# A change to a kernel

A Trainium2 kernel in raw Bass. Each change is traced through the code before it is run; then its result is given, and at the end why.

## The inputs

From the reference program:

~~~python
D_MODEL = 1024
BATCH = 1
SEQ = 512
DEPTH = 2
DEC_BATCH = 8
DEC_SEQ = 8
PAST_LEN = 2048
PAGE_SIZE = 128
N_HEADS = D_MODEL // 64
QK_NOPE = 64
QK_ROPE = 32
V_HEAD = 64
KV_LORA = D_MODEL // 4
Q_LORA = 3 * D_MODEL // 4
LATENT = KV_LORA + QK_ROPE
ROPE_THETA = 10000.0
ATTN_SCALE = (QK_NOPE + QK_ROPE) ** -0.5
Q_BLOCK = 128
D_POOL = D_MODEL
POOL_WINDOWS = (2, 4, 8, 16)
N_POOL_GROUPS = 4
POOL_GW = D_POOL // N_POOL_GROUPS
POOL_CTX = 15
D_FF = ((8 * D_MODEL // 3 + 127) // 128) * 128
CONV_W = 3
N_IN = Q_LORA + KV_LORA + QK_ROPE + D_POOL + 2 * D_MODEL
EPS = 1e-6
kernel_name = 'hybrid_pool_mla_convffn_decoder_step'
_drawn_inputs = setup_inputs
def setup_inputs(seed: int = 0) -> dict:
    key = jax.random.key(seed)
    ks = iter(list(jax.random.split(key, 32)))
    def nrm(shape, scale=1.0):
        return jax.random.normal(next(ks), shape, jnp.float32) * scale
    def gain(shape):
        return 1.0 + nrm(shape, 0.01)
    n_pages = PAST_LEN // PAGE_SIZE
    n_used = DEC_BATCH * n_pages
    n_phys = n_used + n_used // 4
    return {
        'x_prompt': nrm((BATCH, SEQ, D_MODEL)),
        'x_sample': nrm((DEC_BATCH, DEC_SEQ, D_MODEL)),
        'cache_latent': nrm((DEPTH, n_phys, PAGE_SIZE, LATENT)),
        'state_pool': nrm((DEPTH, DEC_BATCH, POOL_CTX, D_POOL)),
        'state_conv': nrm((DEPTH, DEC_BATCH, CONV_W - 1, 2 * D_FF)),
        'page_table': jax.random.permutation(next(ks), n_phys)[:n_used].reshape(DEC_BATCH, n_pages).astype(jnp.int32),
        'c_prompt': nrm((BATCH, D_MODEL)),
        'c_sample': nrm((DEC_BATCH, D_MODEL)),
        'w_ada': nrm((DEPTH, D_MODEL, 6 * D_MODEL), 0.5 * D_MODEL ** -0.5),
        'b_ada': nrm((DEPTH, 6 * D_MODEL), 0.01),
        'g_attn': gain((DEPTH, D_MODEL)),
        'w_in': nrm((DEPTH, D_MODEL, N_IN), D_MODEL ** -0.5),
        'g_q': gain((DEPTH, Q_LORA)),
        'w_uq': nrm((DEPTH, Q_LORA, N_HEADS * (QK_NOPE + QK_ROPE)), Q_LORA ** -0.5),
        'g_kv': gain((DEPTH, KV_LORA)),
        'w_uk': nrm((DEPTH, KV_LORA, N_HEADS, QK_NOPE), KV_LORA ** -0.5),
        'w_uv': nrm((DEPTH, KV_LORA, N_HEADS, V_HEAD), KV_LORA ** -0.5),
        'w_pool': nrm((DEPTH, N_POOL_GROUPS, POOL_GW, POOL_GW), POOL_GW ** -0.5),
        'pool_scale': gain((DEPTH, D_POOL)),
        'w_out': nrm((DEPTH, D_MODEL, D_MODEL), D_MODEL ** -0.5),
        'g_ffn': gain((DEPTH, D_MODEL)),
        'w_up': nrm((DEPTH, D_MODEL, 2 * D_FF), D_MODEL ** -0.5),
        'w_conv': nrm((DEPTH, CONV_W, 2 * D_FF), CONV_W ** -0.5),
        'b_conv': nrm((DEPTH, 2 * D_FF), 0.01),
        'w_down': nrm((DEPTH, D_FF, D_MODEL), D_FF ** -0.5),
        'g_final': gain((D_MODEL,)),
    }
def setup_inputs(seed=0):
    import zlib
    import numpy as np
    out = dict(_drawn_inputs(seed))
    spreads = {}
    factors = {'cache_latent': 4.098,
     'b_ada': 3.213,
     'g_attn': 5.98,
     'g_q': 27.622,
     'g_kv': 27.04,
     'pool_scale': 24.2,
     'g_ffn': 19.848,
     'b_conv': 22.733,
     'g_final': 30.28}
    for name, (base, spread) in spreads.items():
        noise = np.random.default_rng([zlib.crc32(name.encode()), seed]).standard_normal(out[name].shape)
        drawn = base * np.exp(spread * noise) if base else spread * noise
        out[name] = jnp.asarray(drawn.astype(out[name].dtype))
    for name, factor in factors.items():
        out[name] = (out[name] * factor).astype(out[name].dtype)
    return out
~~~

## The kernel

This version passes the check below. Parts that the changes do not touch are left out, as marked.

~~~python
import numpy as np
import concourse.bass as bass
from concourse import mybir
F32 = mybir.dt.float32
F32R = mybir.dt.float32r
I32 = mybir.dt.int32
ALU = mybir.AluOpType
ACT = mybir.ActivationFunctionType
AX = mybir.AxisListType
D = 1024
DEPTH = 2
TP, NB, NS = 512, 8, 8
TS = NB * NS
T = TP + TS
HT = T // 2
PAST, PAGE = 2048, 128
NPG = PAST // PAGE
NH, DN, DR, DV = 16, 64, 32, 64
# ... lines 19 to 22 left out
CTX = 15
DF = 2816
EPS = 1e-6
KD, KQ, KF = D // 128, QL // 128, DF // 128
# ... lines 27 to 31 left out
NC = 1 + NB
# ... lines 33 to 39 left out
P_GA, P_GF, P_PS, P_BA, P_GQ, P_GK, P_ALL = 0, 8, 16, 24, 72, 78, 80
class Signal:
    def __init__(self, sem, per_layer, ahead=0):
        self.sem, self.per_layer, self.ahead = sem, per_layer, ahead
    def at(self, l, k):
        return l * self.per_layer + (k + self.ahead)
def build(nc, A, O):
# ... lines 47 to 58 left out
    ident = keep("ident", [128, 128])
    ident_r = keep("ident_r", [128, 128], F32R)
    ones = keep("ones", [128, 128])
    causal = keep("causal", [128, 128])
    causal_s = keep("causal_s", [128, 2 * TS - NS])
    ramp = keep("ramp", [128, 4, 16])
    par = keep("par", [128, P_ALL])
    convp = keep("convp", [128, 2, 2 * 2 * KF])
    conv_prev = keep("conv_prev", [128, 2 * NB, 2 * KF])
# ... lines 68 to 70 left out
    cond = keep("cond", [128, KD, 32])
    g_fin = keep("g_fin", [128, KD])
    eps = keep("eps", [128, 1])
    softm = keep("softm", [128, 48])
    tab = keep("tab", [1, NB * NPG], I32)
# ... lines 76 to 78 left out
    tmp = keep("tmp", [128, 2, T])
    arena = place[0]
    def at(name, shape, off, dt=F32):
        return nc.alloc_sbuf_tensor_at(name, shape, dt, offset=off)
    B = T * 4
# ... lines 84 to 113 left out
    xs = at("xs", [128, KD, TS], cq_at + 4 * B)
# ... lines 115 to 127 left out
    rows = at("rows", [128, 17, 128], q_at)
    pool_prev = at("pool_prev", [128, NB * CTX, KD], q_at + 17 * 512)
# ... lines 130 to 165 left out
    rows_next = at("rows_next", [128, 17, 128], arena + 2 * KD * B + 2 * KF * B)
    conv_rows = at("conv_rows", [126, 7, 128], arena)
    rows_in = at("rows_in", [128, 5, D], arena)
    c_rows = at("c_rows", [NC, D], arena + 20480)
    gf_rows = at("gf_rows", [KD, 128], arena + 28672)
    yT = at("yT", [128, KD, T], arena)
    y_rows = at("y_rows", [128, 2, D], arena + KD * B)
    PS = nc.alloc_psum_tensor("PS", [128, 8, 512], F32)
    def signal(name, per_layer=0, ahead=0):
        return Signal(nc.alloc_semaphore(name), per_layer, ahead)
# ... lines 176 to 187 left out
    N_TILE = dict(qkv=10, u=8, uq=12, pool=8, g=16, uk=8, uv=4, out=8, up=44, down=8)
# ... lines 189 to 200 stand in the diff
    ada_ev, ada_T, mod_ev = signal("ada_ev", 6, 2), signal("ada_T", 6), signal("mod_ev", 6)
    cond_zero = signal("cond_zero")
    sq, sq_used = signal("sq", 2 * KD), signal("sq_used", 2 * KD, 2)
    ssum, ssum_p, root = signal("ssum", 4), signal("ssum_p", 4), signal("root", 4)
# ... lines 205 to 227 left out
    act_hi_done, act_ready = signal("act_hi_done", KF), signal("act_ready", KF, 1)
# ... lines 229 to 235 stand in the diff
        if n < 2 * KD:
# ... lines 237 to 239 left out
        return PS[:, 2 * (j % 2):2 * (j % 2) + 2, 0:HT]
# ... lines 241 to 259 stand in the diff
                    dst, landed, _ = ada_slot(l, n)
                    sp.dma_start(dst, A["w_ada"][l, 128 * k:128 * k + 128, D * r:D * r + D]).then_inc(landed.sem, 16)
                def ring_load(n):
# ... lines 263 to 266 left out
                    conditioning(l, n)
# ... lines 268 to 277 stand in the diff
                    for r, (name, n) in zip((P_GA, P_GF, P_PS, P_BA, P_GQ, P_GK), (("g_attn", 8), ("g_ffn", 8), ("pool_scale", 8), ("b_ada", 48), ("g_q", 6), ("g_kv", 2))):
                        sp.dma_start(rows[r:r + n, 0, :], A[name][bass.ds(l, 1)].rearrange("a (n p) -> (a n) p", p=128)).then_inc(par_in.sem, 16)
                    wc = A["w_conv"][bass.ds(l, 1)].rearrange("a c (n p) -> (a c n) p", p=128)
# ... lines 281 to 302 stand in the diff
                    ring_load(2 * KD + 2 * u - 3)
                def u_unit(f):
                    unit(l, U_U + f, f % 2, raw[:, f % 2].rearrange("p (k n) -> p k n", k=8),
                         A["w_in"][l, :, C_U + 128 * f:C_U + 128 * f + 128].rearrange("(k p) n -> p k n", p=128))
# ... lines 307 to 316 left out
                with sp.Fori(0, 4) as i:
                    for s in range(2):
                        dst = raw[:, s, 0:768].rearrange("p (k h n) -> p k h n", k=KQ, h=2)
# ... lines 320 to 323 left out
                with sp.Fori(0, 2) as i:
                    for s in range(2):
                        dst = raw[:, s, 0:768].rearrange("p (k h n) -> p k h n", k=KQ, h=4)
# ... lines 327 to 339 left out
                for w, u0 in ((A["w_uk"], U_UK), (A["w_uv"], U_UV)):
                    for s in range(2):
                        unit(l, u0 + s, s, raw[:, s].rearrange("p (k n) -> p k n", k=2),
                             w[bass.ds(l, 1)].rearrange("a (k p) h n -> p (a k) (h n)", p=128)[:, :, 512 * s:512 * s + 512])
                wo = A["w_out"]
                def keys_of(b):
# ... lines 346 to 351 stand in the diff
                sp.wait_ge(k_asm.sem, k_asm.at(l, NH))
# ... lines 353 to 356 left out
                sp.dma_start(wuv[:], A["w_uv"][bass.ds(l, 1)].rearrange("a (k p) h n -> p (a k) (h n)", p=128)).then_inc(wuv_in.sem, 16)
# ... lines 358 to 372 left out
                for w in range(24):
# ... lines 374 to 383 left out
                    if l + 1 < DEPTH and 2 <= w < 2 + 2 * KD:
# ... lines 385 to 389 left out
                        conditioning(l + 1, n)
                    if l + 1 < DEPTH and w == 4:
# ... lines 392 to 397 stand in the diff
                pieces = loads_before(u + 4) - loads_before(u + 2) if not isinstance(i, int) else 0
                act.wait_ge(loaded[slot].sem, 16 * (l * LOADS + loads_before(u + 2) + pieces * i))
                act.wait_ge(unit_used.sem, unit_used.at(l, u + 2 * i - 1))
                nc.scalar.activation(whi[:, slot, 0:width(u)], raw[:, slot, 0:width(u)], ACT.Copy).then_inc(hi_ready.sem, 1)
# ... lines 402 to 424 stand in the diff
            def token_root(l, k):
                act.wait_ge(ssum_p.sem, ssum_p.at(l, k + 1))
                nc.scalar.activation(softm[:, 0:5], PS[:, 6, 384:389], ACT.Sqrt, bias=eps[:, 0:1], scale=1.0 / D).then_inc(root.sem, 1)
            def high_parts(l, k, shift):
                for f in range(KD):
                    act.wait_ge(scaled.sem, scaled.at(l, KD * k + f + 1))
                    nc.scalar.activation(h_hi[:, f, 0:TP], xn[:, f % 4, 0:TP], ACT.Identity, bias=mod[:, shift + f, 0:1], scale=1.0).then_inc(affine.sem, 1)
                    if f == 3:
                        act.wait_ge(scaled_s.sem, scaled_s.at(l, k + 1))
                        nc.scalar.activation(h_hi[:, :, TP:T], xs[:], ACT.Copy).then_inc(affine_s.sem, 1)
# ... lines 435 to 444 left out
            def tile_of(t, f):
                return two(t[:, bass.ds(f, 1), :].rearrange("p a b -> p (a b)"))
            for l in range(DEPTH):
                def conditioned_rows(l, r, dst):
                    act.wait_ge(ada_used.sem, ada_used.at(l, KD * r + KD))
# ... lines 450 to 480 stand in the diff
                def to_ckv(f, s):
                    nc.scalar.activation(tile_of(ckv, f), bank_pair(s), ACT.Copy).then_inc(free["qkv"].sem, 1)
                def tile(u, evac, f):
                    act.wait_ge(unit_used.sem, unit_used.at(l, u + 1))
                    hi(l, u + 2, 0, u % 2)
# ... lines 486 to 491 stand in the diff
                act.wait_ge(kr_p.sem, kr_p.at(l, 1))
# ... lines 493 to 569 left out
                for c in range(KC):
                    for g in range(2):
                        last = nc.scalar.activation(qlat[:, c].rearrange("p b (h g) s -> p g h b s", g=2)[:, g],
# ... lines 573 to 584 left out
                def latent_output(b):
                    act.wait_ge(so_T.sem, so_T.at(l, b + 1))
                    for c in range(KC):
                        last = nc.scalar.activation(olatT[:, c, :, b, :], PS[:, 7, 256 + 128 * c:384 + 128 * c].rearrange("p (h s) -> p h s", h=NH), ACT.Copy)
# ... lines 589 to 629 left out
                def up_tile(j, s):
# ... lines 631 to 643 left out
                    prev = conv_prev[:, :, bass.ds(f, 1)].rearrange("p (b r) o -> p b (r o)", b=NB)
# ... lines 645 to 675 left out
                def down_squares(m):
                    act.wait_ge(x_down.sem, x_down.at(l, m + 1))
                    act.wait_ge(sq_used.sem, sq_used.at(l + 1, m - 1))
                    nc.scalar.activation(tmp[:, m % 2, :], x[:, m, :], ACT.Square).then_inc(sq.sem, 1)
                for w in range(22):
                    hi(l, U_DOWN + 2 + w, 0, w % 2)
                    if w == 1:
                        state_rows()
# ... lines 684 to 695 stand in the diff
                if n < 4:
# ... lines 697 to 701 left out
            act.wait_ge(lat_out.sem, lat_out.at(DEPTH, 0))
            act.wait_ge(last_out.sem, last_out.at(DEPTH, 0))
        @block.gpsimd
        def _(pool):
            pool.sem_inc(lo_ready.sem, 2)
# ... lines 707 to 739 left out
        def _(dve):
# ... lines 741 to 753 left out
            def add_squares(l, k, f, s):
                if not (isinstance(f, int) and f == 0):
                    v.drain()
                dve.wait_ge(sq.sem, sq.at(l, f + (KD * k + 1)))
                if isinstance(f, int) and f == 0:
                    v.tensor_copy(sumsq[:], tmp[:, s, :]).then_inc(sq_used.sem, 1)
                else:
                    v.tensor_tensor(sumsq[:], sumsq[:], tmp[:, s, :], ALU.add).then_inc(sq_used.sem, 1)
            def sum_squares(l):
                add_squares(l, 0, 0, 0)
                add_squares(l, 0, 1, 1)
                with dve.Fori(1, KD // 2 - 1) as i:
                    add_squares(l, 0, 2 * i, 0)
                    add_squares(l, 0, 2 * i + 1, 1)
                add_squares(l, 0, KD - 2, 0)
# ... lines 769 to 777 stand in the diff
                    c = 128 * n
                    w = min(128, T - c)
                    v.tensor_scalar(diag[:, c:c + w], ident[:, 128 - w:128], softm[:, 5 + n:6 + n], None, ALU.mult).then_inc(diag_set.sem, 1)
            def normalise(l, k, gain, shift):
                def samples(ap):
                    return ap.rearrange("p f (b s) -> p f b s", b=NB)
                def each(ap):
                    return ap.unsqueeze(3).broadcast_to([128, KD, NB, NS])
                def scale_tile(f):
                    v.scalar_tensor_tensor(xn[:, f % 4, 0:TP], x[:, f, 0:TP], gain[:, f, 0:1], PS[:, 7, :], ALU.mult, ALU.mult).then_inc(scaled.sem, 1)
# ... lines 788 to 809 stand in the diff
            def residual(l, phase, gate, u0, units, m, s):
                dve.wait_ge(unit_used.sem, unit_used.at(l, u0 + units * (m + 1)))
                xm = flat(x[:, bass.ds(m, 1), :])
                g = mod[:, bass.ds(m + gate, 1), :].rearrange("p a b -> p (a b)")
# ... lines 814 to 819 left out
            for l in range(DEPTH):
                if l == 0:
                    sum_squares(0)
                def modulation(l, r, biased=True):
                    dve.wait_ge(ada_T.sem, ada_T.at(l, r + 1))
# ... lines 825 to 831 stand in the diff
                            last = v.tensor_copy(vector[:, :, c, :], turned[:, :, 0:NC])
                    last.then_inc(mod_ev.sem, 1)
                def first_gain(l):
                    v.drain()
                    dve.wait_ge(par_ev.sem, par_ev.at(l, 1))
# ... lines 837 to 841 left out
                if l == 0:
                    modulation(l, 0, biased=False)
# ... lines 844 to 849 stand in the diff
                    o = US + b * (CTX + NS)
                    v.tensor_copy(uext[:, :, o:o + CTX], pool_prev[:, b * CTX:(b + 1) * CTX, :].rearrange("p r f -> p f r"))
                def latent_squares(src, n, dst, s0):
# ... lines 853 to 866 left out
                for g in range(1, 4):
                    v.drain()
                    last = v.tensor_tensor(two(krope[:]), PS[32 * g:32 * g + 32, 0:2, 0:HT], two(krope[:]), ALU.add)
# ... lines 870 to 876 stand in the diff
                v.tensor_tensor(tmp[0:DR, 1, :], tmp[0:DR, 1, :], rope[0:DR, 1, :], ALU.mult)
                v.tensor_tensor(krope[:], krope[:], rope[0:DR, 0, :], ALU.mult)
                v.drain()
                v.tensor_tensor(krope[:], krope[:], tmp[0:DR, 1, :], ALU.add)
                modulation(l, 3)
                dve.wait_ge(root.sem, root.at(l, 2))
# ... lines 883 to 911 left out
                def window_mean(g):
                    u = uext[:, 2 * g:2 * g + 2, :]
                    src, d = u, 1
                    for n in range(g + 1):
                        dst = win if (g - n) % 2 == 0 else win2[g]
                        v.tensor_tensor(dst[:, :, 2 * d - 1:], src[:, :, 2 * d - 1:], src[:, :, d - 1:UE - d], ALU.add)
                        v.drain()
                        src, d = dst, 2 * d
# ... lines 920 to 933 left out
# ... lines 934 to 940 stand in the diff
                    v.tensor_scalar(two(uext[:, m, 0:T]), PS[:, b:b + 2, 0:HT], par[:, P_PS + m:P_PS + m + 1], None, ALU.mult).then_inc(free["pool"].sem, 1)
                def gated_tile(m):
                    dve.wait_ge(free["g"].sem, free["g"].at(l, GATE_ORDER.index(("a", m)) + 1))
                    v.tensor_tensor(uext[:, m, 0:T], uext[:, m, 0:T], gate_a[:, m % 2, :], ALU.mult).then_inc(gated.sem, 1)
# ... lines 945 to 995 left out
                for h in range(NH):
# ... lines 997 to 1000 left out
                    if h == 3:
                        for j in range(1, 4):
                            last = v.tensor_copy(qrs[32 * j:32 * j + 32], qrs[0:DR])
# ... lines 1004 to 1114 left out
                for m in range(KD):
# ... lines 1116 to 1125 left out
                    if l + 1 == DEPTH:
                        if m == 0:
                            dve.wait_ge(cl_out.sem, cl_out.at(l, 14 * 16))
                        v.tensor_scalar(yT[:, m, :], x[:, m, :], g_fin[:, m:m + 1], None, ALU.mult).then_inc(fin_norm.sem, 1)
# ... lines 1130 to 1132 left out
            for n in range(5):
                dve.wait_ge(fin_T.sem, n + 1)
# ... lines 1135 to 1137 left out
                v.tensor_scalar(y_rows[:, n % 2, :].rearrange("p (a b) -> p a b", a=2), PS[:, b:b + 2, :], softm[:, 5 + n:6 + n], None, ALU.mult).then_inc(fin_ev.sem, 1)
        @block.tensor
        def _(pe):
            mm = nc.tensor.matmul
# ... lines 1142 to 1159 stand in the diff
            def weights(part, slot, k, m):
                return part[:, slot, m * k:m * k + m]
            def products(slot, nk, xh, xl, k0, j, first=True, last=True, m=128):
# ... lines 1163 to 1176 left out
            def first_two(l, u0, tile_ready, tiles_before, samples_ready=None):
# ... lines 1178 to 1197 left out
                    r = half_products(1, k, 1)
# ... lines 1199 to 1205 stand in the diff
                    r = mm(PS[:, 6 + half, 0:HT], ones[:], src[:, half * HT:half * HT + HT], start=True, stop=True)
                r.then_inc(ssum_p.sem, 1)
            def token_sums(l, k):
# ... lines 1209 to 1213 left out
                pe.wait_ge(sq.sem, sq.at(l, tiles))
# ... lines 1215 to 1219 left out
            def spread_inverse(l, k):
                for i, n in enumerate((4, 0, 1, 2, 3)):
                    c = 128 * n
                    pe.wait_ge(diag_set.sem, diag_set.at(l, 5 * k + i + 1))
                    out = PS[:, 7, c:c + 128] if n < 4 else PS[:, 6, 256:256 + TS]
                    mm(out, ones[:], diag[:, c:min(c + 128, T)], start=True, stop=True).then_inc(rinv_p.sem, 1)
            for l in range(DEPTH):
                def ada_step(l, n):
                    r, k = divmod(n, KD)
                    src, landed, count = ada_slot(l, n)
                    if k == 0:
                        pe.wait_ge(ada_ev.sem, ada_ev.at(l, r - 1))
                    pe.wait_ge(landed.sem, landed.at(l, 16 * count))
                    for j in range(4):
                        o = mm(PS[32 * j:32 * j + 32, 4 + r % 2, 0:256], cond[:, k, :], src[:, 256 * j:256 * j + 256],
                               start=k == 0, stop=k == KD - 1)
                    o.then_inc(ada_used.sem, 1)
                def ada_turn(l, r, src):
                    pe.wait_ge(ada_ev.sem, ada_ev.at(l, r + 1))
# ... lines 1239 to 1284 stand in the diff
                pe.wait_ge(free["qkv"].sem, free["qkv"].at(l, 7))
                pe.wait_ge(kr_in.sem, kr_in.at(l, 16))
                for r in range(2):
                    for o in (h_hi, h_lo):
                        for half in range(2):
                            for g in range(4):
                                k = 4 * r + g
                                last = mm(PS[32 * g:32 * g + 32, half, 0:HT], kr_raw[:, DR * k:DR * k + DR], o[:, k, half * HT:half * HT + HT].bitcast(F32),
                                          start=(r == 0 and o is h_hi), stop=(r == 1 and o is h_lo))
                last.then_inc(kr_p.sem, 1)
                ada_pair(6)
                ada_pair(7)
                for f in range(KD):
# ... lines 1298 to 1311 stand in the diff
                        pe.wait_ge(mod_ev.sem, mod_ev.at(l, 4))
                        over_partitions(l, sumsq, 1)
                    if f == 4:
                        pe.wait_ge(root.sem, root.at(l, 2))
                        over_partitions(l, kv_sum[:, 0, :], 2)
                ada_turn(l, 5, ada_rows)
                pe.wait_ge(root.sem, root.at(l, 3))
                pe.wait_ge(ckvn.sem, ckvn.at(l, 1))
                pe.wait_ge(mod_ev.sem, mod_ev.at(l, 6))
                for n in range(5):
# ... lines 1322 to 1328 stand in the diff
                pe.wait_ge(lat_ev.sem, lat_ev.at(l, 5))
# ... lines 1330 to 1581 left out
                for m in range(KD):
# ... lines 1583 to 1585 left out
                    for c in range(3):
# ... lines 1587 to 1592 left out
                        products(w % 2, min(8, KF - 8 * c), act_hi, act_lo, 8 * c, m % 2, first=c == 0, last=c == 2).then_inc(unit_used.sem, 1)
                        if l + 1 < DEPTH:
                            if w == 2:
                                pe.wait_ge(cl_ev.sem, cl_ev.at(l, 1))
                            if 2 <= w < 2 + 2 * KD:
                                ada_step(l + 1, w - 2)
# ... lines 1599 to 1605 stand in the diff
                b = (4, 0, 2)[n % 3]
                if n >= 3:
                    pe.wait_ge(fin_ev.sem, n - 2)
                for f in range(KD):
                    if n == 0:
                        pe.wait_ge(fin_norm.sem, f + 1)
                    o = 128 * (f % 4)
                    r = turn(PS[:, b + f // 4, o:o + 128], yT[:, f, c:c + 128], 128)
                r.then_inc(fin_T.sem, 1)
# ... lines 1615 to 1620 left out
def constants():
# ... lines 1622 to 1628 left out
    ramp = np.ones((4, 16), np.float32)
    for g, w in enumerate(WINDOWS):
        ramp[g, :15] = w / np.minimum(np.arange(15) + 1.0, w)
    return {
# ... lines 1633 to 1637 left out
        "ramp": np.tile(ramp.reshape(1, 64), (128, 1)).astype(np.float32),
        "rope": np.ascontiguousarray(rope.reshape(128, 2 * T)).astype(np.float32),
    }
def kernel(**inputs):
# ... lines 1642 to 1644 left out
    arrays, A, O = {}, {}, {}
# ... lines 1646 to 1649 left out
    for name, a in arrays.items():
        A[name.removeprefix("t_")] = nc.dram_tensor(name, a.shape, mybir.dt.from_np(a.dtype), kind="ExternalInput").ap()
    for name, shape in _OUT:
        O[name] = nc.dram_tensor("o_" + name, shape, F32, kind="ExternalOutput").ap()
# ... lines 1654 to 1656 left out
~~~

## The check

Each version is built for the chip and then run in the instruction-level simulator with its race detector on. The run must end, and the outputs must be finite and agree with the reference within bounds. A version can fail by a data race, a semaphore race, a deadlock, NaN or inf, wrong values, a read of memory that it has not written, or a refusal by the build. The simulator fills memory that was never written with NaN and refuses most reads of bytes that still belong to an earlier tile. The race detector takes semaphore waits and drains, with what follows from them, as order. Queue order serves between TensorE's matmuls and transposes, except in the row-tile case below; on another engine it does not order a compute instruction's write after an earlier compute instruction's read, whatever the distance. It also counts as data races, when nothing orders them, two engines on one PSUM bank and 32-partition quadrant, reads included; two matmuls from different row tiles of one tiling mode into one bank and quadrant; and two Pool instructions in which different Q7 cores both read or both write the same 16 partitions, the cores being counted from each operand's start partition. A wait on an engine's compute instruction covers its earlier compute instructions. Most reads of SBUF or PSUM bytes last written under another tensor's name are refused, padding included.

## Change 1, to the kernel above

~~~diff
--- before.py
+++ after.py
@@ -189,12 +189,14 @@
     full = {k: signal(f"full_{k}", N_TILE[k]) for k in ("pool", "uk", "uv")}
     free = {k: signal(f"free_{k}", n, 2) for k, n in N_TILE.items()}
     const_in, x_in, tab_in = signal("const_in"), signal("x_in"), signal("tab_in")
+    ident_in, cond_in, cond_T = signal("ident_in"), signal("cond_in"), signal("cond_T")
     eps_set, start_T, start_ev = signal("eps_set"), signal("start_T"), signal("start_ev")
     cond_ready = signal("cond_ready")
-    fin_norm, fin_T, fin_ev, fin_rinv = signal("fin_norm"), signal("fin_T"), signal("fin_ev"), signal("fin_rinv")
+    fin_norm, fin_T, fin_ev = signal("fin_norm"), signal("fin_T"), signal("fin_ev")
     y_out = [signal("y_out0"), signal("y_out1")]
-    PAR_LOADS = 13
-    par_in, rope_in = signal("par_in", 16 * PAR_LOADS), signal("rope_in", 16)
+    PAR_LOADS, STATE_LOADS = 9, 4
+    par_in, state_in, rope_in = signal("par_in", 16 * PAR_LOADS), signal("state_in", 16 * STATE_LOADS), signal("rope_in", 16)
+    state_T, state_ev = signal("state_T", 1), signal("state_ev", 1)
     par_T, par_ev, prev_T, prev_ev = signal("par_T", 1), signal("par_ev", 1), signal("prev_T", 1), signal("prev_ev", 1)
     ada_in = [signal(f"ada_in{s}", 16 if s < 16 else 16 * 8) for s in range(20)]
     ada_used = signal("ada_used", ADA)
@@ -229,7 +231,7 @@
     cl_T, cl_ev = signal("cl_T", 1), signal("cl_ev", 1)
     cl_out = signal("cl_out", 14 * 16)
     x_new, x_down = signal("x_new", 1, 1), signal("x_down", KD)
-    passed = [nc.alloc_semaphore(f"passed_{e}") for e in ("sp", "act", "dve", "pe", "pool")]
+    passed = [nc.alloc_semaphore(f"passed_{e}") for e in ("act", "dve", "pe")]
     def two(ap):
         return ap.rearrange("p (a b) -> p a b", a=2)
     def ada_slot(l, n):
@@ -241,19 +243,21 @@
     with nc.Block() as block:
         @block.sync
         def _(sp):
+            for dst, src in ((ident, "ident"), (ones, "ones")):
+                sp.dma_start(dst[:], A[src]).then_inc(ident_in.sem, 16)
+            sp.dma_start(c_rows[0:1, :], A["c_prompt"]).then_inc(cond_in.sem, 16)
+            sp.dma_start(c_rows[1:NC, :], A["c_sample"]).then_inc(cond_in.sem, 16)
+            sp.dma_start(gf_rows[:], A["g_final"].rearrange("(n p) -> n p", p=128)).then_inc(cond_in.sem, 16)
             sp.dma_start(rows_in[:, 0:4, :], A["x_prompt"][0].rearrange("(n p) d -> p n d", p=128)).then_inc(x_in.sem, 16)
             sp.dma_start(rows_in[0:TS, 4, :], A["x_sample"].rearrange("b s d -> (b s) d")).then_inc(x_in.sem, 16)
-            for dst, src in ((ident, "ident"), (ones, "ones"), (causal, "causal"), (causal_s, "causal_s")):
-                sp.dma_start(dst[:], A[src]).then_inc(const_in.sem, 16)
-            sp.dma_start(ramp[:].rearrange("p a b -> p (a b)"), A["ramp"]).then_inc(const_in.sem, 16)
-            sp.dma_start(c_rows[0:1, :], A["c_prompt"]).then_inc(const_in.sem, 16)
-            sp.dma_start(c_rows[1:NC, :], A["c_sample"]).then_inc(const_in.sem, 16)
-            sp.dma_start(gf_rows[:], A["g_final"].rearrange("(n p) -> n p", p=128)).then_inc(const_in.sem, 16)
-            sp.dma_start(tab[:], A["page_table"].rearrange("b n -> (b n)").rearrange("(o n) -> o n", o=1)).then_inc(tab_in.sem, 16)
+            def constants_in():
+                for dst, src in ((causal, "causal"), (causal_s, "causal_s")):
+                    sp.dma_start(dst[:], A[src]).then_inc(const_in.sem, 16)
+                sp.dma_start(ramp[:].rearrange("p a b -> p (a b)"), A["ramp"]).then_inc(const_in.sem, 16)
+                sp.dma_start(tab[:], A["page_table"].rearrange("b n -> (b n)").rearrange("(o n) -> o n", o=1)).then_inc(tab_in.sem, 16)
             def unit(l, u, slot, dst, src):
                 sp.wait_ge(lo_ready.sem, lo_ready.at(l, u - 1))
                 sp.dma_start(dst, src).then_inc(loaded[slot].sem, 16)
-            sp.wait_ge(tab_in.sem, 16)
             for l in range(DEPTH):
                 def conditioning(l, n):
                     r, k = divmod(n, KD)
@@ -268,10 +272,7 @@
                 def cq_unit(u):
                     unit(l, u, u % 2, raw[:, u % 2].rearrange("p (k n) -> p k n", k=8),
                          A["w_in"][l, :, 128 * u:128 * u + 128].rearrange("(k p) n -> p k n", p=128))
-                if l == 0:
-                    for n in range(2 * KD):
-                        conditioning(l, n)
-                else:
+                if l > 0:
                     cq_unit(0)
                     cq_unit(1)
                 def parameters(l, rows):
@@ -281,22 +282,26 @@
                     sp.dma_start(rows[0:88, 1, :], wc[0:88]).then_inc(par_in.sem, 16)
                     sp.dma_start(rows[0:44, 2, :], wc[88:132]).then_inc(par_in.sem, 16)
                     sp.dma_start(rows[44:88, 2, :], A["b_conv"][bass.ds(l, 1)].rearrange("a (n p) -> (a n) p", p=128)).then_inc(par_in.sem, 16)
+                def states(l, rows):
                     scv = A["state_conv"][bass.ds(l, 1)].rearrange("a b r (n p) -> (a b r n) p", p=128)
-                    sp.dma_start(rows[:, 3:8, :], scv[0:640].rearrange("(c r) p -> r c p", r=128)).then_inc(par_in.sem, 16)
-                    sp.dma_start(rows[0:64, 8, :], scv[640:704]).then_inc(par_in.sem, 16)
+                    sp.dma_start(rows[:, 3:8, :], scv[0:640].rearrange("(c r) p -> r c p", r=128)).then_inc(state_in.sem, 16)
+                    sp.dma_start(rows[0:64, 8, :], scv[640:704]).then_inc(state_in.sem, 16)
                     spl = A["state_pool"][bass.ds(l, 1)].rearrange("a b r (n p) -> (a b r n) p", p=128)
-                    sp.dma_start(rows[:, 9:16, :], spl[0:896].rearrange("(c r) p -> r c p", r=128)).then_inc(par_in.sem, 16)
-                    sp.dma_start(rows[0:64, 16, :], spl[896:960]).then_inc(par_in.sem, 16)
+                    sp.dma_start(rows[:, 9:16, :], spl[0:896].rearrange("(c r) p -> r c p", r=128)).then_inc(state_in.sem, 16)
+                    sp.dma_start(rows[0:64, 16, :], spl[896:960]).then_inc(state_in.sem, 16)
                 if l == 0:
                     parameters(0, rows)
+                    for n in range(2 * KD):
+                        conditioning(l, n)
+                        if n in (9, 12):
+                            cq_unit(n // 12)
+                    states(0, rows)
+                    constants_in()
                 else:
                     sp.wait_ge(x_new.sem, x_new.at(l, 0))
                     sp.wait_ge(prev_T.sem, prev_T.at(l, 1))
                 sp.dma_start(rope[:].rearrange("p a b -> p (a b)"), A["rope"]).then_inc(rope_in.sem, 16)
                 sp.dma_start(kr_raw[:].rearrange("p (k n) -> p k n", k=KD), A["w_in"][l, :, C_KR:C_KR + DR].rearrange("(k p) n -> p k n", p=128)).then_inc(kr_in.sem, 16)
-                if l == 0:
-                    cq_unit(0)
-                    cq_unit(1)
                 for u in range(2, U_U):
                     cq_unit(u)
                     ring_load(2 * KD + 2 * u - 4)
@@ -346,6 +351,8 @@
                     for j in range(NPG):
                         page = sp.value_load(tab[0:1, b * NPG + j:b * NPG + j + 1], min_val=0, max_val=A["cache_latent"].shape[1] - 1)
                         sp.dma_start(pages[b % 3][:, j, :], A["cache_latent"][l, bass.ds(page, 1)].rearrange("b k c -> (b k) c")).then_inc(pages_in[b % 3][j // 4].sem, 16)
+                if l == 0:
+                    sp.wait_ge(tab_in.sem, 16)
                 sp.wait_ge(unit_used.sem, unit_used.at(l, U_OUT))
                 keys_of(0)
                 sp.wait_ge(qlat_p.sem, qlat_p.at(l, 1))
@@ -392,6 +399,7 @@
                         sp.wait_ge(act_ready.sem, act_ready.at(l, KF))
                         sp.wait_ge(cl_T.sem, cl_T.at(l, 1))
                         parameters(l + 1, rows_next)
+                        states(l + 1, rows_next)
         @block.scalar
         def _(act):
             def hi(l, u, i, slot):
@@ -402,23 +410,25 @@
             for phase in ("qkv", "u", "uq", "g", "uk", "uv", "up"):
                 act.sem_inc(free[phase].sem, 2)
             act.sem_inc(ada_ev.sem, 2)
+            act.wait_ge(cond_T.sem, 1)
+            act.wait_ge(cond_zero.sem, 1)
+            nc.scalar.activation(cond[:, :, 0:NC], PS[:, 4, 0:KD * NC].rearrange("p (a b) -> p a b", a=KD), ACT.Copy)
+            nc.scalar.activation(g_fin[:], PS[:, 4, 128:128 + KD], ACT.Copy)
+            nc.scalar.activation(ident_r[:], ident[:], ACT.Copy)
+            nc.scalar.drain().then_inc(cond_ready.sem, 1)
+            def first_square(f):
+                act.wait_ge(start_ev.sem, f + 1)
+                act.wait_ge(sq_used.sem, sq_used.at(0, f - 1))
+                nc.scalar.activation(tmp[:, f % 2, :], x[:, f, :], ACT.Square).then_inc(sq.sem, 1)
             for f in range(KD):
                 act.wait_ge(start_T.sem, f + 1)
                 b = 2 * (f % 2)
                 nc.scalar.activation(x[:, f, 0:TP], PS[:, b, 0:TP], ACT.Copy)
                 nc.scalar.activation(x[:, f, TP:T], PS[:, b + 1, 0:TS], ACT.Copy).then_inc(start_ev.sem, 1)
-            act.wait_ge(start_T.sem, KD + 1)
-            act.wait_ge(cond_zero.sem, 1)
-            nc.scalar.activation(cond[:, :, 0:NC], PS[:, 4, 0:KD * NC].rearrange("p (a b) -> p a b", a=KD), ACT.Copy)
-            nc.scalar.activation(g_fin[:], PS[:, 4, 128:128 + KD], ACT.Copy)
-            nc.scalar.activation(ident_r[:], ident[:], ACT.Copy)
-            nc.scalar.drain().then_inc(cond_ready.sem, 1)
+                if f > 0:
+                    first_square(f - 1)
+            first_square(KD - 1)
             act.wait_ge(eps_set.sem, 1)
-            def norm_squares(l):
-                with act.Fori(0, KD // 2) as i:
-                    for s in range(2):
-                        act.wait_ge(sq_used.sem, sq_used.at(l, 2 * i + s - 1))
-                        nc.scalar.activation(tmp[:, s, :], x[:, bass.ds(2 * i + s, 1), :].rearrange("p a b -> p (a b)"), ACT.Square).then_inc(sq.sem, 1)
             def root_of(l, k, n):
                 act.wait_ge(ssum_p.sem, ssum_p.at(l, k + 1))
                 nc.scalar.activation(two(kv_sum[:, 1, :] if k == 2 else rinv[:]), PS[:, 6:8, 0:HT], ACT.Sqrt, bias=eps[:, 0:1], scale=1.0 / n).then_inc(root.sem, 1)
@@ -450,31 +460,30 @@
                     if r > 0 or l > 0:
                         act.wait_ge(ada_T.sem, ada_T.at(l, r))
                     nc.scalar.activation(dst[:], PS[:, 4 + r % 2, 0:256], ACT.Copy).then_inc(ada_ev.sem, 1)
+                def parameter_columns(l, a):
+                    act.wait_ge(par_T.sem, par_T.at(l, 1))
+                    nc.scalar.activation(par[:], PS[:, a, 0:P_ALL], ACT.Copy)
+                    nc.scalar.activation(convp[:].rearrange("p a b -> p (a b)"), PS[:, a, 80:256], ACT.Copy).then_inc(par_ev.sem, 1)
+                def state_columns(l, a, b, c):
+                    act.wait_ge(state_T.sem, state_T.at(l, 1))
+                    cp = conv_prev[:].rearrange("p a b -> p (a b)")
+                    nc.scalar.activation(cp[:, 0:512], PS[:, b, :], ACT.Copy)
+                    nc.scalar.activation(cp[:, 512:704], PS[:, a, c:c + 192], ACT.Copy).then_inc(state_ev.sem, 1)
+                def pool_columns(l):
+                    act.wait_ge(prev_T.sem, prev_T.at(l, 1))
+                    pp = pool_prev[:].rearrange("p a b -> p (a b)")
+                    nc.scalar.activation(pp[:, 0:512], PS[:, 4, :], ACT.Copy)
+                    nc.scalar.activation(pp[:, 512:960], PS[:, 5, 0:448], ACT.Copy).then_inc(prev_ev.sem, 1)
                 if l == 0:
-                    norm_squares(0)
-                token_root(l, 0)
-                if l == 0:
+                    parameter_columns(0, 0)
                     conditioned_rows(l, 0, ada_rows)
+                    token_root(l, 0)
+                    hi(l, 0, 0, 0)
+                    hi(l, 1, 0, 1)
                     conditioned_rows(l, 1, ada_rows)
                 else:
-                    hi(l, 0, 0, 0)
-                    hi(l, 1, 0, 1)
-                def parameter_columns(l, a, b):
-                    act.wait_ge(par_T.sem, par_T.at(l, 1))
-                    nc.scalar.activation(par[:], PS[:, a, 0:P_ALL], ACT.Copy)
-                    nc.scalar.activation(convp[:].rearrange("p a b -> p (a b)"), PS[:, a, 80:256], ACT.Copy)
-                    cp = conv_prev[:].rearrange("p a b -> p (a b)")
-                    nc.scalar.activation(cp[:, 0:512], PS[:, b, :], ACT.Copy)
-                    nc.scalar.activation(cp[:, 512:704], PS[:, a, 256:448], ACT.Copy).then_inc(par_ev.sem, 1)
-                if l == 0:
-                    parameter_columns(0, 0, 1)
-                act.wait_ge(prev_T.sem, prev_T.at(l, 1))
-                pp = pool_prev[:].rearrange("p a b -> p (a b)")
-                nc.scalar.activation(pp[:, 0:512], PS[:, 4, :], ACT.Copy)
-                nc.scalar.activation(pp[:, 512:960], PS[:, 5, 0:448], ACT.Copy).then_inc(prev_ev.sem, 1)
-                if l == 0:
-                    hi(l, 0, 0, 0)
-                    hi(l, 1, 0, 1)
+                    token_root(l, 0)
+                    pool_columns(l)
                 high_parts(l, 0, 0)
                 def to_cq(f, s):
                     nc.scalar.activation(tile_of(cq, f), bank_pair(s), ACT.Copy).then_inc(free["qkv"].sem, 1)
@@ -486,6 +495,9 @@
                     evac(f, u % 2)
                 for u in range(6):
                     tile(U_CQ + u, to_cq, u)
+                    if l == 0 and u == 1:
+                        pool_columns(l)
+                        state_columns(l, 6, 7, 0)
                 conditioned_rows(l, 2, ada_rows)
                 for u in range(2):
                     tile(U_KV + u, to_ckv, u)
@@ -684,12 +696,17 @@
                     if l + 1 < DEPTH and w in (10, 18):
                         conditioned_rows(l + 1, w // 10 - (w == 10), next_rows)
                     if l + 1 < DEPTH and w == 20:
-                        parameter_columns(l + 1, 5, 7)
+                        parameter_columns(l + 1, 5)
+                    if l + 1 < DEPTH and w == 21:
+                        state_columns(l + 1, 5, 7, 256)
                     if w >= 3 and w % 3 == 0:
                         down_squares(w // 3 - 1)
+                if l + 1 < DEPTH:
+                    hi(l + 1, 0, 0, 0)
+                    hi(l + 1, 1, 0, 1)
                 down_squares(KD - 1)
                 act.wait_ge(cl_out.sem, cl_out.at(l, 14 * 16))
-                act.sem_inc(passed[1], 1)
+                act.sem_inc(passed[0], 1)
             token_root(DEPTH, 0)
             for n in range(5):
                 act.wait_ge(fin_ev.sem, n + 1)
@@ -769,9 +786,8 @@
                 v.drain().then_inc(ssum.sem, 1)
             def inverse_tokens(l, k, per_token=False):
                 dve.wait_ge(root.sem, root.at(l, k + 1))
-                last = v.reciprocal(softm[:, 5:10], softm[:, 0:5])
+                v.reciprocal(softm[:, 5:10], softm[:, 0:5])
                 if per_token:
-                    last.then_inc(fin_rinv.sem, 1)
                     return
                 v.drain()
                 for n in (4, 0, 1, 2, 3):
@@ -788,22 +804,24 @@
                 def low_part(f):
                     dve.wait_ge(affine.sem, affine.at(l, KD * k + f + 1))
                     v.scalar_tensor_tensor(h_lo[:, f, 0:TP], xn[:, f % 4, 0:TP], mod[:, shift + f, 0:1], h_hi[:, f, 0:TP].bitcast(F32), ALU.add, ALU.subtract).then_inc(h_tile.sem, 1)
-                v.tensor_tensor(samples(xs[:]), samples(x[:, :, TP:T]), each(gain[:, :, 1:NC]), ALU.mult)
-                v.drain()
                 dve.wait_ge(rinv_p.sem, rinv_p.at(l, 5 * k + 5))
                 scale_tile(0)
                 scale_tile(1)
                 low_part(0)
                 scale_tile(2)
                 low_part(1)
+                v.tensor_tensor(samples(xs[:]), samples(x[:, :, TP:T]), each(gain[:, :, 1:NC]), ALU.mult)
+                scale_tile(3)
+                v.drain()
                 v.tensor_tensor(xs[:], xs[:], PS[:, 6, 256:256 + TS].unsqueeze(1).broadcast_to([128, KD, TS]), ALU.mult)
-                scale_tile(3)
+                low_part(2)
                 v.drain()
                 v.tensor_tensor(samples(xs[:]), samples(xs[:]), each(mod[:, shift:shift + KD, 1:NC]), ALU.add).then_inc(scaled_s.sem, 1)
-                low_part(2)
+                scale_tile(4)
+                low_part(3)
                 dve.wait_ge(affine_s.sem, affine_s.at(l, k + 1))
                 v.tensor_tensor(h_lo[:, :, TP:T], xs[:], h_hi[:, :, TP:T].bitcast(F32), ALU.subtract).then_inc(h_samples.sem, 1)
-                for f in range(3, KD):
+                for f in range(4, KD):
                     if f + 1 < KD:
                         scale_tile(f + 1)
                     low_part(f)
@@ -825,7 +843,7 @@
                     vector = mod[:, KD * r:KD * r + KD, :].rearrange("p (j c) n -> p j c n", c=2)
                     bias = par[:, P_BA + KD * r:P_BA + KD * r + KD].rearrange("p (j c) -> p j c", c=2)
                     for c in range(2):
-                        turned = PS[:, 6, 128 * c:128 * c + 128].rearrange("p (j n) -> p j n", j=4)
+                        turned = PS[:, 4 if l == 0 and r < 2 else 6, 128 * c:128 * c + 128].rearrange("p (j n) -> p j n", j=4)
                         if biased:
                             last = v.tensor_tensor(vector[:, :, c, :], turned[:, :, 0:NC], bias[:, :, c].unsqueeze(2).broadcast_to([128, 4, NC]), ALU.add)
                         else:
@@ -844,6 +862,8 @@
                     modulation(l, 1, biased=False)
                     first_gain(0)
                 normalise(l, 0, gain1, 0)
+                if l == 0:
+                    dve.wait_ge(const_in.sem, 16 * 3)
                 dve.wait_ge(prev_ev.sem, prev_ev.at(l, 1))
                 v.memset(uext[:, :, 0:CTX], 0.0)
                 for b in range(NB):
@@ -870,7 +890,7 @@
                 last.then_inc(free["qkv"].sem, 2)
                 v.drain()
                 dve.wait_ge(rope_in.sem, rope_in.at(l, 16))
-                dve.sem_inc(passed[2], 1)
+                dve.sem_inc(passed[1], 1)
                 half_turn = [(j + 16) % 32 for j in range(32)]
                 v.stream_shuffle(tmp[0:DR, 1, :], krope[:], mask=half_turn)
                 v.drain()
@@ -934,7 +954,7 @@
                     v.drain().then_inc(y_ready.sem, 1)
                 window_mean(0)
                 dve.wait_ge(free["uq"].sem, free["uq"].at(l, 12))
-                dve.sem_inc(passed[2], 1)
+                dve.sem_inc(passed[1], 1)
                 def pool_tile(m):
                     dve.wait_ge(full["pool"].sem, full["pool"].at(l, m + 1))
                     b = 4 + 2 * (m % 2)
@@ -1142,18 +1162,18 @@
             pe.sem_inc(unit_used.sem, 2)
             def turn(out, src, k):
                 return nc.tensor.transpose(out, src, ident[0:k, 0:k])
+            pe.wait_ge(ident_in.sem, 32)
+            pe.wait_ge(cond_in.sem, 48)
+            for f in range(KD):
+                turn(PS[:, 4, NC * f:NC * f + NC], c_rows[:, 128 * f:128 * f + 128], NC)
+            turn(PS[:, 4, 128:128 + KD], gf_rows[:], KD).then_inc(cond_T.sem, 1)
             pe.wait_ge(x_in.sem, 32)
-            pe.wait_ge(const_in.sem, 16 * 8)
             for f in range(KD):
                 if f >= 2:
                     pe.wait_ge(start_ev.sem, f - 1)
                 for n in range(4):
                     turn(PS[:, 2 * (f % 2), 128 * n:128 * n + 128], rows_in[:, n, 128 * f:128 * f + 128], 128)
                 turn(PS[:, 2 * (f % 2) + 1, 0:TS], rows_in[0:TS, 4, 128 * f:128 * f + 128], TS).then_inc(start_T.sem, 1)
-            for f in range(KD):
-                turn(PS[:, 4, NC * f:NC * f + NC], c_rows[:, 128 * f:128 * f + 128], NC)
-            turn(PS[:, 4, 128:128 + KD], gf_rows[:], KD).then_inc(start_T.sem, 1)
-            pe.wait_ge(start_ev.sem, KD)
             pe.wait_ge(cond_ready.sem, 1)
             def use(l, u):
                 pe.wait_ge(lo_ready.sem, lo_ready.at(l, u + 1))
@@ -1199,7 +1219,7 @@
                 r.then_inc(unit_used.sem, 1)
             def banks_free_of(l, phase, but=0):
                 pe.wait_ge(free[phase].sem, free[phase].at(l, N_TILE[phase] - but))
-                pe.sem_inc(passed[3], 1)
+                pe.sem_inc(passed[2], 1)
             def over_partitions(l, src, k):
                 pe.wait_ge(ssum.sem, ssum.at(l, k + 1))
                 for half in range(2):
@@ -1239,46 +1259,58 @@
                     if r > 0 or l > 0:
                         pe.wait_ge(mod_ev.sem, mod_ev.at(l, r))
                     for c in range(2):
-                        o = turn(PS[:, 6, 128 * c:128 * c + 128], src[:, 128 * c:128 * c + 128], 128)
+                        o = turn(PS[:, 4 if l == 0 and r < 2 else 6, 128 * c:128 * c + 128], src[:, 128 * c:128 * c + 128], 128)
                     o.then_inc(ada_T.sem, 1)
-                def turn_parameters(l, rows, a, b):
+                def turn_parameters(l, rows, a):
                     pe.wait_ge(par_in.sem, par_in.at(l, 16 * PAR_LOADS))
                     turn(PS[:, a, 0:80], rows[0:80, 0, :], 80)
                     turn(PS[:, a, 80:168], rows[0:88, 1, :], 88)
-                    turn(PS[:, a, 168:256], rows[0:88, 2, :], 88)
+                    turn(PS[:, a, 168:256], rows[0:88, 2, :], 88).then_inc(par_T.sem, 1)
+                def turn_states(l, rows, a, b, c0):
+                    pe.wait_ge(state_in.sem, state_in.at(l, 16 * STATE_LOADS))
                     for c in range(4):
                         turn(PS[:, b, 128 * c:128 * c + 128], rows[:, 3 + c, :], 128)
-                    turn(PS[:, a, 256:384], rows[:, 7, :], 128)
-                    turn(PS[:, a, 384:448], rows[0:64, 8, :], 64).then_inc(par_T.sem, 1)
+                    turn(PS[:, a, c0:c0 + 128], rows[:, 7, :], 128)
+                    turn(PS[:, a, c0 + 128:c0 + 192], rows[0:64, 8, :], 64).then_inc(state_T.sem, 1)
+                def turn_pool(l, prev):
+                    pe.wait_ge(state_in.sem, state_in.at(l, 16 * STATE_LOADS))
+                    for c in range(7):
+                        turn(PS[:, 4 + c // 4, 128 * (c % 4):128 * (c % 4) + 128], prev[:, 9 + c, :], 128)
+                    turn(PS[:, 5, 384:448], prev[0:64, 16, :], 64).then_inc(prev_T.sem, 1)
                 if l == 0:
-                    for n in range(12):
+                    pe.wait_ge(start_ev.sem, KD)
+                    turn_parameters(l, rows, 0)
+                    for n in range(KD):
                         ada_step(l, n)
                     token_sums(l, 0)
-                    pe.wait_ge(root.sem, root.at(l, 1))
+                    for n in range(KD, 12):
+                        ada_step(l, n)
                     ada_turn(l, 0, ada_rows)
+                    spread_inverse(l, 0)
                     for n in range(12, 2 * KD):
                         ada_step(l, n)
-                    turn_parameters(l, rows, 0, 1)
                     ada_turn(l, 1, ada_rows)
                     pe.wait_ge(mod_ev.sem, mod_ev.at(l, 2))
-                    pe.sem_inc(passed[3], 1)
+                    pe.sem_inc(passed[2], 1)
                 else:
                     token_sums(l, 0)
-                prev = rows if l == 0 else rows_next
-                for c in range(7):
-                    turn(PS[:, 4 + c // 4, 128 * (c % 4):128 * (c % 4) + 128], prev[:, 9 + c, :], 128)
-                turn(PS[:, 5, 384:448], prev[0:64, 16, :], 64).then_inc(prev_T.sem, 1)
-                spread_inverse(l, 0)
+                    turn_pool(l, rows_next)
+                    spread_inverse(l, 0)
                 pe.wait_ge(par_ev.sem, par_ev.at(l, 1))
                 def ada_pair(i):
                     ada_step(l, 2 * KD + 2 * i)
                     ada_step(l, 2 * KD + 2 * i + 1)
                 first_two(l, U_CQ, h_tile, 0, h_samples)
-                pe.wait_ge(prev_ev.sem, prev_ev.at(l, 1))
+                if l == 0:
+                    turn_pool(l, rows)
+                    turn_states(l, rows, 6, 7, 0)
                 for u in range(2, 8):
                     use(l, U_CQ + u)
                     pe.wait_ge(free["qkv"].sem, free["qkv"].at(l, u - 1))
                     products(u % 2, KD, h_hi, h_lo, 0, u % 2).then_inc(unit_used.sem, 1)
+                    if u == 2:
+                        pe.wait_ge(prev_ev.sem, prev_ev.at(l, 1))
+                        pe.wait_ge(state_ev.sem, state_ev.at(l, 1))
                     if u == 7:
                         ada_turn(l, 2, ada_rows)
                     ada_pair(u - 2)
@@ -1298,14 +1330,14 @@
                     use(l, U_U + f)
                     if f < 2:
                         pe.wait_ge(free["qkv"].sem, free["qkv"].at(l, 8 + 2 * f))
-                        pe.sem_inc(passed[3], 1)
+                        pe.sem_inc(passed[2], 1)
                     pe.wait_ge(free["u"].sem, free["u"].at(l, f - 1))
                     products(f % 2, KD, h_hi, h_lo, 0, f + 1).then_inc(unit_used.sem, 1)
                     if f == 1:
                         ada_turn(l, 3, ada_rows)
                     if f == 5:
                         pe.wait_ge(root.sem, root.at(l, 3))
-                        pe.sem_inc(passed[3], 1)
+                        pe.sem_inc(passed[2], 1)
                         ada_turn(l, 4, ada_rows)
                     ada_pair(8 + f)
                     if f == 3:
@@ -1322,7 +1354,7 @@
                     m = 128 if n < 4 else TS
                     if n >= 2:
                         pe.wait_ge(lat_ev.sem, lat_ev.at(l, n - 1))
-                        pe.sem_inc(passed[3], 1)
+                        pe.sem_inc(passed[2], 1)
                     for c in range(KC):
                         turn(PS[0:m, 4 + n % 2, 128 * c:128 * c + 128], ckv[:, c, 128 * n:128 * n + m], 128)
                     turn(PS[0:m, 4 + n % 2, KVL:LAT], krope[:, 128 * n:128 * n + m], DR).then_inc(lat_T.sem, 1)
@@ -1599,7 +1631,10 @@
                             if w in (11, 19):
                                 ada_turn(l + 1, w // 19, next_rows)
                             if w == 20:
-                                turn_parameters(l + 1, rows_next, 5, 7)
+                                turn_parameters(l + 1, rows_next, 5)
+                            if w == 21:
+                                pe.wait_ge(par_ev.sem, par_ev.at(l + 1, 1))
+                                turn_states(l + 1, rows_next, 5, 7, 256)
             token_sums(DEPTH, 0)
             for n in range(5):
                 c = min(128 * n, T - 128)
~~~

### Trace

1. Hunks in order.
- 189: new `ident_in`, `cond_in`, `cond_T`, `state_in/T/ev`; `fin_rinv` removed; `PAR_LOADS` 13 becomes 9 + 4.
- 229: `passed` has three entries.
- 241, 268, 281: SP loads reordered; `states` split off; `cq_unit(0/1)` inside conditioning; `tab_in` wait removed.
- 346, 392: `tab_in` wait before `keys_of(0)`; `states(l + 1, rows_next)` added.
- 402: ACT reads bank 4 first; squares interleaved with the `x` copies.
- 450, 486, 684: ACT evacuations split (banks 0, 4/5, 6/7, 5/7); `hi` earlier.
- 769, 788: `fin_rinv` increment dropped; `normalise` reordered (`xs`, `xn`).
- 825, 844, 870, 934: `turned` in bank 4 for l=0, r<2; `const_in` wait on DVE; `passed` renumbered.
- 1142 to 1599: PE mirrors all of this.

2. DMA counts. Every wait is for a full total: `ident_in` 2 loads, 32; `cond_in` 3 loads, 48; `const_in` causal, causal_s, ramp, 48; `par_in` 6 + 3 = 9 loads, 144 then 288; `state_in` 4 loads, 64 then 128. The Trainium skill, "DMA: Bandwidth & Descriptors", says that only the full count means landed, and no partial count is waited on. `cq_unit(n // 12)` gives unit 0 at n=9 and unit 1 at n=12. `tab` is read in `keys_of`, behind the moved wait.

3. Start. PE writes bank 4 and increments `cond_T`; ACT waits for it, which also covers `ident`. PE meanwhile writes banks 0 to 3, and `cond_ready` precedes `ada_step` into bank 4. Is the read of `x` ordered without the old drain? `first_square(f)` waits `start_ev >= f + 1`, carried by the second copy of tile f. `sq_used.at(0, f - 1)` is f+1: 1, 2, 3 (f=2, DVE has consumed `tmp[:, 0]`), up to 8, as in the removed loop. PE tile f needs `start_ev >= f - 1`, which ACT gives before square f-3. No cycle forms.

4. Layer 0 banks before `first_two`.
- Bank 0: `start_ev >= 8`, `turn_parameters`, ACT on `par_T`, then `par_ev` is waited before `first_two`.
- Bank 4: steps 0 to 7; ACT reads at `ada_used` 8; `ada_turn(0)` waits `ada_ev` 3; DVE reads at `ada_T` 1; `ada_turn(1)` waits `mod_ev` 1.
- Bank 5: steps 8 to 15 accumulate. The Trainium skill, "PSUM — Partial Sum Buffer", limits the clearing of written-bits to the bank written, so turns in bank 4 and matmuls in 6/7 leave the group intact.
- The removed `root` wait kept `ada_turn(0)` off bank 6 during `token_root`; that turn now targets bank 4.
- `spread_inverse` writes banks 6/7 after `diag_set`, which follows `root` 1, hence after ACT's read of bank 6.

5. Can `spread_inverse` before `ada_turn(1)` deadlock? It would if DVE called `inverse_tokens(l, 0)` after `modulation(l, 1)`. Lines 842 to 846 run `modulation(l, 0)`, `modulation(l, 1)`, `first_gain(0)`, `normalise` with no such call, and `normalise` is fully printed without one. So the call precedes `modulation(l, 0)`, in left-out lines. It needs `root` 1, which needs `token_sums` and `ada_used` 8, both earlier on PE. The chain completes.

6. `normalise`, slots `xn[f % 4]`.
- `scale_tile(4)` and `(5)` overwrite slots 0, 1; `low_part(0)`, `(1)` precede both drains.
- `scale_tile(6)` overwrites slot 2; `low_part(2)` precedes the second drain.
- `scale_tile(7)` overwrites slot 3, read by `low_part(3)` after the last drain. Is that unordered? `low_part(5)` waits `affine` 6; ACT waited `scaled` 6, the increment of `scale_tile(5)`, issued after `low_part(3)`, so it covers that read. `scale_tile(7)` follows this wait.
- `xs`: write, drain, multiply, drain, add with `scaled_s`, read after `affine_s`. ACT increments `affine` 4 before waiting `scaled_s`, so `low_part(3)` proceeds.
- The removed leading drain came after an instruction that already read `gain` and `x`, so it did not supply the order from their writers. The tail of `first_gain` is left out.

7. Layer 0 after `first_two`. `turn_pool` writes banks 4/5 after `mod_ev` 2 and `ada_ev` 4. `turn_states(l, rows, 6, 7, 0)` writes bank 7, last read by `scale_tile(7)`, and bank 6 columns 0:192, last read by the `xs` multiply. `first_two` takes `h_tile` and `h_samples`; its waits are left out, but its products consume `h_lo` tile 7, whose `low_part(7)` is issued after both reads. Columns match: `PS[:, 6, 0:192]` goes to `cp[:, 512:704]`. `ada_pair(0)` into bank 4 follows the `prev_ev` and `state_ev` waits at u=2. ACT reaches those copies after `tile(1)`, which needs `hi(3)`, so `cq_unit(3)`, behind ring loads 16 and 17; their waits are left out. Products at u=2 precede the waits; their bank argument is unchanged.

8. Layer 1 preparation. At w=20 PE writes bank 5 columns 0:256; at w=21 it waits `par_ev` 2 before writing 256:448, which keeps PE and ACT apart on bank 5. ACT reaches `parameter_columns` after unit 20 only. Does `turn_pool(1, rows_next)` collide with `state_columns` on bank 5, or `spread_inverse` on bank 7? `token_sums` waits on `sq`, whose increments from `down_squares(6)` (w=21) and `(7)` come after `state_columns` on ACT. `conv_prev` reaches later ACT readers through `state_ev`, PE, `unit_used`. SP's `prev_T` wait still covers every PE read of `rows_next`.

9. Moved `hi`. `hi(l + 1, 0)` and `(l + 1, 1)` wait for the last two down units and the SP loads; PE finishes those units without `down_squares(7)`. In layer 0, `whi` is now written after `ada_used` 8 instead of 16, and `rows` is read later than before; the offsets of `whi`, the ada slots and `rows` are left out.

10. Remaining names. `ramp` is covered by the DVE wait, and the masks follow through that wait itself or through later DVE signals. No printed line waits on `fin_rinv` or `passed`; an increment nobody waits on orders nothing. The GpSimd block is left out.

11. Weighing. No printed line yields a fault: counts agree, each moved PSUM access has a wait, and no cycle was found. The riskiest accesses are `scale_tile(7)` over `low_part(3)`, closed by the `affine` wait in `low_part(5)`, and `turn_states` into banks 6/7, closed through `h_tile`. The residual risk is an overlap among unprinted offsets (step 9), which would show as a data race. The forecast is a pass.

Verdict before the run: it passes the check (chance of passing: 75 in 100).

### Result

The version passed the check. It also gave the right result on a Trainium2 chip.

## Why change 1 passed

A near version failed with a data race:

~~~text
PsumBankConflict: PSUM bank conflict (core 0): Activation READ(PS) and the earlier PE WRITE(PS) both use PSUM bank 5, partitions 0-31, and nothing orders them: the earlier instruction is PE instruction #7272 and engine Activation is only synchronized with PE instructions through #7267.
Prior Instruction I-16562 :  PE Matmult out=[dt.float32@PS_set+2816:[[4096, 128], [1, 128]]] in=[dt.float32@ident_53_set:[[128, 128], [1, 128]], dt.float32@rows_next_150_set+896:[[2176, 128], [1, 128]]] start_tensor_calc=True stop_tensor_calc=True is_transpose=True tile_size=(128, 128) tile_position=(0, 0) 
[cut]
~~~

From that version to this one:

~~~diff
--- before.py
+++ after.py
@@ -698,4 +698,5 @@
                     if l + 1 < DEPTH and w == 20:
                         parameter_columns(l + 1, 5)
+                    if l + 1 < DEPTH and w == 21:
                         state_columns(l + 1, 5, 7, 256)
                     if w >= 3 and w % 3 == 0:
@@ -1632,4 +1633,6 @@
                             if w == 20:
                                 turn_parameters(l + 1, rows_next, 5)
+                            if w == 21:
+                                pe.wait_ge(par_ev.sem, par_ev.at(l + 1, 1))
                                 turn_states(l + 1, rows_next, 5, 7, 256)
             token_sums(DEPTH, 0)
~~~

The tightest place is PSUM bank 5 during the preparation of layer 1. The check counts two engines on one bank and quadrant as a race unless a wait orders them. The Trainium skill, "PSUM — Partial Sum Buffer", says the same of the chip, even at disjoint columns.

In the earlier kernel `par_T` came on the last turn into the bank, so ACT's wait covered every write. The change moves `par_T` to the third turn, and `turn_states` writes columns 256:448 afterwards.

In the near version `turn_states` followed at once at `w == 20`. I-16562 writes offset 2816 = 5 × 512 + 256 from `rows_next` offset 896 = 7 × 128. That is `turn(PS[:, a, c0:c0 + 128], rows[:, 7, :], 128)`. It is #7272, five after #7267, which fits the `par_T` turn followed by four turns into bank 7. The message is cut before it names the ACT read. Of the printed ACT reads of bank 5 there, `conditioned_rows` is waited for by `ada_turn` at `w == 19`, and `state_columns` waits for `state_T`, which follows #7272. That leaves the two copies in `parameter_columns`, ordered only by `par_T`.

This version puts `pe.wait_ge(par_ev.sem, par_ev.at(l + 1, 1))` before `turn_states`. The value 2 arrives with the `convp` copy, which covers the `par` copy before it, so both reads finish first. A version with this wait and the call left at `w == 20` was not run.

The trace in hindsight. One phrase of step 7 is wrong as written: the `xs` multiply reads bank 6 at columns 256:320, not 0:192. It is the last reader of the bank, which is what the ordering needs, so the conclusion of the step holds. Step 8 named the deciding line, the `par_ev` 2 wait that keeps PE and ACT apart on bank 5. Step 11 did not list that place among the riskiest.

Several steps rested on left-out lines. Step 6 lacked the tail of `first_gain`, and step 10 lacked the readers of the masks and the GpSimd block. Step 5 inferred where `inverse_tokens` is called. Step 7 inferred the waits inside `first_two`. Step 8 assumed that `tiles` in `token_sums` reaches the squares after `state_columns`. Step 9 lacked the offsets of `whi`, the ada slots and `rows`.

The pass settles these doubts for the check: no deadlock, no overlap and no unordered access was reported.

To carry over. When one signal over a group of PSUM writes is split in two, check whether the second group writes a bank that another engine reads after the first signal. Disjoint columns do not separate them, so the reads and the second group's writes must be ordered, as here by TensorE's wait for that reader's completion signal.
